# A change to a kernel

A Trainium2 kernel in raw Bass. Each change is traced through the code before it is run; then its result is given, and at the end why.

## The inputs

From the reference program:

~~~python
D_MODEL = 1024
BATCH = 1
SEQ = 256
DEPTH = 2
N_MIXERS = 2
N_A_LAYERS = (DEPTH + 1) // 2
N_B_LAYERS = DEPTH // 2
EPS = 1e-6
D_FF = ((8 * D_MODEL // 3 + 127) // 128) * 128
A_DK = 128
A_DV = 128
A_HEADS = D_MODEL // A_DK
A_CONV = 4
A_CHUNK = 64
B_HD = 64
B_HEADS = D_MODEL // B_HD
B_KV_HEADS = 4
B_WINDOW = 128
B_BLOCK = 128
DEPTH_2 = 1
HEAD_DIM = 64
ATTN_Q_HEADS = D_MODEL // (2 * HEAD_DIM)
ATTN_KV_HEADS = ATTN_Q_HEADS // 4
ATTN_GROUP = ATTN_Q_HEADS // ATTN_KV_HEADS
ATTN_WIDTH = ATTN_Q_HEADS * HEAD_DIM
KV_WIDTH = ATTN_KV_HEADS * HEAD_DIM
WINDOW = 128
BLOCK = 128
ROPE_THETA = 500000.0
ROT_DIM = HEAD_DIM // 4
RWKV_HEADS = D_MODEL // (2 * HEAD_DIM)
RWKV_WIDTH = RWKV_HEADS * HEAD_DIM
DECAY_RANK = 64
ICLR_RANK = 64
GATE_RANK = 128
N_BRANCH = 2
D_FF_2 = 4 * D_MODEL
PLE_DIM = 256
NORM_EPS = 1e-6
GN_EPS = 64e-5
O_Q = 0
O_K = O_Q + ATTN_WIDTH
O_V = O_K + KV_WIDTH
O_RWKV = O_V + KV_WIDTH
O_GATE = O_RWKV + RWKV_COLS
_drawn_inputs = setup_inputs
def setup_inputs(seed=0):
    out = dict(first_inputs(seed))
    for name, value in second_inputs(seed + 1).items():
        if name != "x":
            out[name + "_2"] = value
    return out
def setup_inputs(seed=0):
    import zlib
    import numpy as np
    out = dict(_drawn_inputs(seed))
    spreads = {}
    factors = {'ffn1_norm': 3.741,
     'ffn2_norm': 4.946,
     'a_out_norm': 4.998,
     'b_sinks': 8.577,
     'q_norm_2': 8.0,
     'k_norm_2': 8.0,
     'sink_2': 8.0,
     'w2_2': 4.435,
     'k_k_2': 4.038,
     'k_a_2': 3.266,
     'lnx_w_2': 3.857,
     'lnx_b_2': 8.0,
     'norm_ple_2': 26.328,
     'b_b_in': 6.519,
     'b_b_out': 6.877}
    for name, (base, spread) in spreads.items():
        noise = np.random.default_rng([zlib.crc32(name.encode()), seed]).standard_normal(out[name].shape)
        drawn = base * np.exp(spread * noise) if base else spread * noise
        out[name] = __import__('jax').numpy.asarray(drawn.astype(out[name].dtype))
    for name, factor in factors.items():
        out[name] = (out[name] * factor).astype(out[name].dtype)
    return out
~~~

## The kernel

This version passes the check below. Parts that the changes do not touch are left out, as marked.

~~~python
import numpy as np
import concourse.bass as bass
from concourse import mybir
F32 = mybir.dt.float32
F32R = mybir.dt.float32r
U32 = mybir.dt.uint32
ALU = mybir.AluOpType
ACT = mybir.ActivationFunctionType
AX = mybir.AxisListType
P = 128
T = 256
NB = T // P
D = 1024
KD = D // P
# ... lines 15 to 18 left out
EPS = 1e-6
# ... lines 20 to 34 left out
    where, cols = {}, 0
# ... lines 36 to 39 left out
CONST_AT, CONST_COLS = _places(CONST_PARTS)
# ... lines 41 to 59 left out
        for half in (0, 8):
# ... lines 61 to 83 left out
ROWS_A = {}
ROWS_B = {}
# ... lines 86 to 90 left out
        ROWS_A[name] = (at, n)
# ... lines 92 to 105 left out
PIECE_OF, FILL_OF, COUNT_OF = {}, {}, {}
# ... lines 107 to 125 left out
class Chain:
    def __init__(self, eng, sem):
        self.eng, self.sem, self.n, self.turn = eng, sem, 0, 0
    def __call__(self, ins):
        self.n += 1
        ins.then_inc(self.sem, 1)
# ... lines 132 to 149 left out
def build(nc, A, out, stop=None):
# ... lines 151 to 155 left out
    xT = fixed.take("xT", [P, KD, T])
    cst = fixed.take("cst", [P, CONST_COLS])
    msk = fixed.take("msk", [P, MASK_COLS], mybir.dt.uint8)
    cols = fixed.take("cols", [P, 2 * P])
    bcast = fixed.take("bcast", [P, 40])
    p_hi = fixed.take("p_hi", [P, 2, T], F32R)
    p_lo = fixed.take("p_lo", [P, 2, T], F32R)
    ba_raw = fixed.take("ba_raw", [P, KD, 16])
    small = fixed.take("small", [P, 64])
    scratch_at = fixed.at
    sq = fixed.take("sq", [P, KD, T])
    rstd = fixed.take("rstd", [P, T])
    full3 = fixed.take("full3", [P, 3, 2, T])
    h_at = fixed.at
    h_hi = fixed.take("h_hi", [P, KD, T], F32R)
    h_lo = fixed.take("h_lo", [P, KD, T], F32R)
# ... lines 172 to 186 left out
        a, b = CONST_AT[name]
        return cst[:, a:b]
    def mask8(name):
# ... lines 190 to 195 stand in the diff
    ident = constant("ident")
    ones = constant("ones")
    ones_head = constant("ones_head")
    eps_col = cst[:, CONST_AT["tiny"][0]:CONST_AT["tiny"][0] + 1]
    one_col = cst[:, CONST_AT["tiny"][0] + 3:CONST_AT["tiny"][0] + 4]
    D_ps = nc.alloc_psum_tensor("dense_ps", [P, 4, 512], F32)
    M_ps = nc.alloc_psum_tensor("mixer_ps", [P, 4, 512], F32)
    sems = {}
    def sem(name):
        if name not in sems:
            sems[name] = nc.alloc_semaphore(name)
        return sems[name]
# ... lines 208 to 211 left out
    lo_ready = sem("lo_ready")
    piece_used = sem("piece_used")
    half_filled = sem("half_filled")
# ... lines 215 to 220 stand in the diff
    rstd_ready = sem("rstd_ready")
    h_ready = sem("h_ready")
    h_rounded, cols_ready = sem("h_rounded"), sem("cols_ready")
# ... lines 224 to 229 left out
    gated = {"gu0": ("ffn1_w_gu", 0), "gu1": ("ffn2_w_gu", 0), "gu2": ("ffn1_w_gu", 1), "gu3": ("ffn2_w_gu", 1)}
    downs = {"down0": ("ffn1_w_down", 0), "down1": ("ffn2_w_down", 0), "down2": ("ffn1_w_down", 1),
             "down3": ("ffn2_w_down", 1)}
# ... lines 233 to 240 stand in the diff
               "ffn2": ["gu2", "down2"], "mixer_b": ["b_in", "b_out"], "ffn3": ["gu3", "down3"],
               "hybrid": ["in2", "up_attn", "up_rwkv", "out2"], "ffn4": ["ff1", "ff2"],
               "ple": ["ple", "ple_gate"]}
    jobs = [j for s in STAGES for j in jobs_of.get(s, [])]
# ... lines 245 to 258 stand in the diff
        chunk_of[j] = n_chunks
# ... lines 260 to 275 stand in the diff
        else:
            eng.wait_ge(piece_used, PIECE_OF[job] + pieces_of[job])
    HEAD_PIECES = [PIECE_OF["b_in"] + i for i in range(4)] + [PIECE_OF["in2"] + i for i in range(2)]
# ... lines 279 to 319 left out
    def banks(first, n, tensor=None):
# ... lines 321 to 325 left out
    a_graw, a_sq, a_ss, a_ln, a_rs, a_norm = (sem(f"a_{n}") for n in ("graw", "sq", "ss", "ln", "rs", "norm"))
# ... lines 327 to 346 left out
    def inverse_pe(pe, nt_of, x, xt, y, ready, batch, last, beside=lambda lv: None):
# ... lines 348 to 382 left out
    def inverse_act(act, y, batch, beside=lambda lv: None):
# ... lines 384 to 389 left out
    def inverse_dve(dve, nt_of, x, xt, batch, last, beside=lambda lv: None):
# ... lines 391 to 584 left out
        f0 = FILL_OF["a_in"]
# ... lines 586 to 588 left out
        def square(g, which):
            c = (2, 0)[which] + g
            act.wait_ge(a_silu, c + 1)
            act.activation(SQ_A[g][:, 4 * which:4 * which + 4, :], qkv[:, 4 * c:4 * c + 4, :], ACT.Square).then_inc(a_sq, 1)
# ... lines 593 to 714 left out
        f0 = FILL_OF["a_in"]
# ... lines 716 to 817 left out
        link(dve.scalar_tensor_tensor(out=gate(G_LOG), in0=gate(SOFT), scalar=-1.0, in1=over_free(small[:, 0:8], 2),
                                      op0=ALU.mult, op1=ALU.mult))
# ... lines 820 to 940 left out
    def att_masks_kept(act, masks):
        act.activation(masks["ident"][:, :], ident, ACT.Copy)
        for i, name in enumerate(masks["names"]):
            last = act.activation(masks["band"][:, i, :], constant(name), ACT.Copy)
        last.then_inc(att_mask, 1)
# ... lines 946 to 1038 left out
    def mixer_b_dve(dve, link, narrow, splits, split_act, before_norm, by_rms):
        f0 = FILL_OF["b_in"]
        def body(c, q):
            ps = D_ps[:, 2 * ((f0 + q) % 2):2 * ((f0 + q) % 2) + 2, :].rearrange("p a (k t) -> p (a k) t", t=T)
# ... lines 1043 to 1053 left out
        f0 = FILL_OF["b_out"]
        for e in range(2):
            wait_half(dve, "b_out", e)
            for k in range(4):
                ps = D_ps[:, 2 * ((f0 + e) % 2) + k // 2, T * (k % 2):T * (k % 2) + T]
# ... lines 1059 to 1066 left out
    gts = m.take("gts", [P, 16, T])
# ... lines 1068 to 1088 left out
    masks_c = {"ident": mm.take("ident_c", [P, P], F32R), "band": mm.take("band_c", [P, 2, T], F32R),
# ... lines 1090 to 1122 left out
    def y_c(i):
        return l_dec[:, 1, i, :]
    def y_sq(i):
# ... lines 1126 to 1131 stand in the diff
    mg_hi = m.take("mg_hi", [P, KD, T], F32R)
    mg_lo = m.take("mg_lo", [P, KD, T], F32R)
    rw_hi = m.take("rw_hi", [P, 4, T], F32R)
# ... lines 1135 to 1137 left out
    ple_gate = m.take("ple_gate", [P, KD, T])
# ... lines 1139 to 1145 left out
    c_sq, c_ss, c_rs, c_qk, c_rot, c_qkv, c_vturn = (sem(f"c_{n}") for n in ("sq", "ss", "rs", "qk", "rot", "qkv", "vturn"))
# ... lines 1147 to 1158 left out
    RT = 4
    def quarter_banks(n):
        return (M_ps if n % 2 == 0 else D_ps)[:, 2:4, :]
# ... lines 1162 to 1168 stand in the diff
    def hybrid_pe(pe, run_narrow, wide):
        f0 = FILL_OF["in2"]
        base_ = len(groups_b)
        scores, turned_, values = att_pe_steps(pe, groups_c, qk, qk, v_tok_c, buf_c, base_, masks_c, places_c(), 1)
# ... lines 1173 to 1178 left out
        def rates(part, d, to):
            p_ = slice(64 * part, 64 * part + 64)
            for i in range(4):
# ... lines 1182 to 1189 stand in the diff
            if (c, kt) == (3, 5):
                pe.wait_ge(c_qk, 1)
                five(constant("rotate"), qk).then_inc(c_rot, 1)
# ... lines 1193 to 1195 left out
            if 0 <= n < 4 and kt == 1:
                if n == 0:
                    pe.wait_ge(c_qkv, 1)
                    pe.wait_ge(att_mask, masks_c["at"])
# ... lines 1200 to 1213 left out
            if (c, kt) == (8, 6):
                pe.wait_ge(dense_drained, 2 + f0 + 8)
# ... lines 1216 to 1218 left out
        pe.wait_ge(dense_drained, 2 + f0 + COUNT_OF["in2"])
# ... lines 1220 to 1376 left out
        mean(RT - 1)
        wide("up_attn", ao_hi_c, ao_lo_c, None, lambda k: variance(RT - 1) if k == 0 else None)
# ... lines 1379 to 1385 stand in the diff
        for c, (a, b) in enumerate(Z_ROWS):
            pool.wait_ge(dense_drained, 2 + FILL_OF["in2"] + 2 + c)
            pool.tensor_tensor(zs[:, a:b, :], zp[:, a:b, 0:T], zp[:, a:b, 2:T + 2], ALU.add).then_inc(c_sum, 1)
# ... lines 1389 to 1395 left out
        pool.wait_ge(r_free, 1)
        pool.tensor_copy(x_r[:, :, :], over_mid(ident, 8))
# ... lines 1398 to 1404 stand in the diff
            a, b = Z_ROWS[part]
            act.wait_ge(c_sum, part + 1)
# ... lines 1407 to 1411 left out
        def rates(order, which, d, tensor, bank):
            act.wait_ge(c_lora, order)
            for i in range(4):
                last = act.activation((l_dec, a_lr)[which][:, d, i, :],
                                      tensor[:, bank + i // 2, T * (i % 2):T * (i % 2) + T], ACT.Sigmoid,
                                      bias=column(("w0_2", "a0_2")[which], 4 * d + i))
            last.then_inc(c_lsig, 1)
        def gates_(c):
# ... lines 1420 to 1426 stand in the diff
        splits(1)
        act.wait_ge(c_ss, 1)
        for i, (a, b) in enumerate([(0, 2), (2, 4), (4, 5)]):
            last = act.activation(sq[:, a:b, :].rearrange("p k t -> p (k t)"), M_ps[:, i, 0:T * (b - a)], ACT.Ln,
                                  bias=eps_col, scale=1.0 / 64)
        link(last)
        act.activation(sq[:, 0:5, :], sq[:, 0:5, :], ACT.Exp, scale=-0.5).then_inc(c_rs, 1)
# ... lines 1434 to 1465 left out
        act.activation(small_r[:, 32:40], small_r[:, 32:40], ACT.Exp, scale=DECAY_RATE).then_inc(r_dec, 1)
        def of_tile(name, i):
            at_ = (ROWS_A[name][0] if name in ROWS_A else P + ROWS_B[name][0]) + i
            return cols[:, at_:at_ + 1]
        def key_square(i):
            if i:
                act.wait_ge(r_ops, i)
            act.activation(kk_rs[:, :], z_row(1, i), ACT.Square, scale=of_tile("k_k_2", i)).then_inc(r_sqk, 1)
            act.activation(kd1[:, :, :], a_lr[:, :, i, :], ACT.Identity, scale=of_tile("k_a_2", i),
                           bias=small_r[:, 40 + i:41 + i]).then_inc(r_kd, 1)
        def key_root(i):
            act.wait_ge(r_ssm, i + 1)
            link(act.activation(kk_rs[:, :], kk_rs[:, :], ACT.Ln, scale=2.0 ** 24))
            act.activation(kk_rs[:, :], kk_rs[:, :], ACT.Exp, scale=-0.5,
                           bias=cst[:, CONST_AT["tiny"][0] + 2:CONST_AT["tiny"][0] + 3]).then_inc(r_rk, 1)
# ... lines 1481 to 1497 left out
        def y_root(i):
            act.wait_ge(r_var, i + 1)
            link(act.activation(y_sq(i), M_ps[:, 3, 0:T], ACT.Ln, scale=1.0 / 64,
                                bias=cst[:, CONST_AT["tiny"][0] + 1:CONST_AT["tiny"][0] + 2]))
            act.activation(y_sq(i), y_sq(i), ACT.Exp, scale=-0.5).then_inc(r_rv, 1)
        def inverse(i):
            more = i + 1 < RT
            def beside(lv):
# ... lines 1506 to 1533 left out
        act.wait_ge(dense_drained, 2 + FILL_OF["in2"] + COUNT_OF["in2"])
# ... lines 1535 to 1543 left out
    def hybrid_dve(dve, link, narrow, splits, split_act, by_rms):
        f0 = FILL_OF["in2"]
        def keep(c, q):
            ps = D_ps[:, 2 * ((f0 + q) % 2):2 * ((f0 + q) % 2) + 2, :].rearrange("p a (k t) -> p (a k) t", t=T)
            if c == 0:
                dve.tensor_tensor(qk[:, 0:4, :], ps, by_rms(4), ALU.mult).then_inc(dense_drained, 1)
            elif c == 1:
                dve.tensor_tensor(qk[:, 4, :], ps[:, 0, :], rstd[:, :], ALU.mult)
                dve.tensor_tensor(v_c[:, 0, :], ps[:, 1, :], rstd[:, :], ALU.mult)
                dve.tensor_tensor(zp[:, 0:2, 1:T + 1], ps[:, 2:4, :], by_rms(2), ALU.mult).then_inc(dense_drained, 1)
            else:
                dve.tensor_tensor(zp[:, 4 * c - 6:4 * c - 2, 1:T + 1], ps, by_rms(4),
                                  ALU.mult).then_inc(dense_drained, 1)
# ... lines 1557 to 1559 left out
        def drained(c):
# ... lines 1561 to 1564 left out
            ps = D_ps[:, 2 * ((f0 + c) % 2):2 * ((f0 + c) % 2) + 2, :].rearrange("p a (k t) -> p (a k) t", t=T)
            dve.tensor_tensor(gts[:, 4 * c - 20:4 * c - 16, :], ps, by_rms(4), ALU.mult).then_inc(dense_drained, 1)
# ... lines 1567 to 1572 left out
            if part == 3:
                last.then_inc(c_shift, 1)
        mu = ROWS_A["shift_mu_2"][0]
# ... lines 1576 to 1585 stand in the diff
        dve.scalar_tensor_tensor(out=qk[:, 0:4, :], in0=qk[:, 0:4, :], scalar=column("q_norm_2"), in1=sq[:, 0:4, :],
                                 op0=ALU.mult, op1=ALU.mult)
        dve.scalar_tensor_tensor(out=qk[:, 4, :], in0=qk[:, 4, :], scalar=column("k_norm_2"), in1=sq[:, 4, :],
# ... lines 1589 to 1619 left out
        both = small_r[:, 16:32].rearrange("p (c b) -> p c b", b=2)
        dve.tensor_tensor(small_r[:, 32:40], both[:, :, 0], both[:, :, 1], ALU.add)
        k_a = ROWS_A["k_a_2"][0]
        dve.tensor_scalar(small_r[:, 40:44], cols[:, k_a:k_a + 4], -1.0, 1.0, ALU.mult, ALU.add).then_inc(r_free, 1)
        def of_tile(name, i):
            at_ = (ROWS_A[name][0] if name in ROWS_A else P + ROWS_B[name][0]) + i
# ... lines 1626 to 1632 left out
        def scans(i):
            if i:
                dve.wait_ge(r_ex, i)
            for d in range(2):
                for b in range(NB):
                    at_ = 16 + 2 * (4 * d + i) + b
# ... lines 1639 to 1781 left out
        def product_of(job, e):
            acc = M_ps if job == "up_rwkv" else D_ps
            pair = 2 * ((FILL_OF[job] + e) % 2)
            return acc[:, pair:pair + 2, :].rearrange("p a (k t) -> p (a k) t", t=T)
        split_act(zs[:, 0:2, :], rw_hi[:, 0:2, :], rw_lo[:, 0:2, :]).then_inc(r_split, 1)
        split_act(zs[:, 2:4, :], rw_hi[:, 2:4, :], rw_lo[:, 2:4, :]).then_inc(r_split, 1)
        splits(1)
        dve.wait_ge(r_split, 2)
        for e in range(2):
            wait_half(dve, "up_attn", e)
            k4 = slice(4 * e, 4 * e + 4)
            dve.tensor_tensor(merged[:, k4, :], product_of("up_attn", e), gts[:, k4, :], ALU.mult).then_inc(dense_drained, 1)
        splits(2)
        dve.wait_ge(dense_drained, 2 + FILL_OF["up_attn"] + 2)
        for e in range(2):
            wait_half(dve, "up_rwkv", e)
            for k in (4 * e, 4 * e + 2):
                k2 = slice(k, k + 2)
                ins = dve.tensor_tensor(branch[:, k2, :], product_of("up_rwkv", e)[:, k % 4:k % 4 + 2, :],
                                        gts[:, 8 + k:10 + k, :], ALU.mult)
                if k % 4:
                    ins.then_inc(dense_drained, 1)
                    dve.wait_ge(dense_drained, 2 + FILL_OF["up_rwkv"] + e + 1)
# ... lines 1805 to 1807 left out
                split_act(merged[:, k2, :], mg_hi[:, k2, :], mg_lo[:, k2, :]).then_inc(m_ready, 1)
# ... lines 1809 to 1811 left out
    def ple_act(act, link, splits):
        splits(5)
        f0 = FILL_OF["ple_gate"]
        for e in range(2):
            wait_half(act, "ple_gate", e)
            ps = D_ps[:, 2 * ((f0 + e) % 2):2 * ((f0 + e) % 2) + 2, :].rearrange("p a (k t) -> p (a k) t", t=T)
# ... lines 1818 to 1829 stand in the diff
            link(dve.tensor_tensor(ple_gate[:, k4, :], ple_gate[:, k4, :], ple_out[:, k4, :], ALU.mult))
            dve.tensor_tensor(xT[:, k4, :], xT[:, k4, :], ple_gate[:, k4, :], ALU.add).then_inc(x_final, 1)
    with nc.Block() as block:
        @block.sync
        def _(sp):
# ... lines 1835 to 1850 left out
            def load_gated(job):
# ... lines 1852 to 1858 left out
                first = 1 if p0 == 0 else 0
# ... lines 1860 to 1900 left out
            def load_rows(names_, loaded=in_loaded):
# ... lines 1902 to 1905 left out
                count = 0
                for name in names_:
                    which, at, n = rows_of(name)
# ... lines 1909 to 1919 left out
                    if name in ("q_norm_2", "k_norm_2"):
                        for s in range(2):
                            sp.dma_start(rows[at:at + 1, which, 64 * s:64 * s + 64], A[name]).then_inc(in_loaded, 16)
# ... lines 1923 to 1928 left out
                    sp.dma_start(rows[at:at + n, which, :], flat.rearrange("(r e) -> r e", e=P)).then_inc(loaded, 16)
# ... lines 1930 to 1959 left out
        def _(pe):
# ... lines 1961 to 1964 left out
            def narrow(job):
                p0, f0 = PIECE_OF[job], FILL_OF[job]
                h0 = h_before(stage_of[job])
                def chunk(j, turn, first=False, beside=lambda c, r: None):
                    pair = (f0 + j) % 2
                    pe.wait_ge(dense_drained, f0 + j + 1 + 2 * turn)
                    for r in range(2):
                        p = p0 + 2 * j + r
                        pe.wait_ge(lo_ready, p + 1 + 4 * turn)
                        for k in range(4):
                            kt = 4 * r + k
                            if first and kt % 2 == 0:
                                pe.wait_ge(h_ready, h0 + kt // 2 + 1)
                            for nt in range(4):
                                def part(w):
                                    return w[:, p % 2, 512 * k + P * nt:512 * k + P * nt + P]
                                o = D_ps[:, 2 * pair + nt // 2, T * (nt % 2):T * (nt % 2) + T]
                                last = three(o, part(w_hi), part(w_lo), h_hi[:, kt, :], h_lo[:, kt, :],
                                             start=kt == 0 and nt % 2 == 0, stop=kt == KD - 1 and nt % 2 == 1)
# ... lines 1984 to 1990 stand in the diff
            def run_narrow(job, beside=None, after_two=lambda: None):
                n = COUNT_OF[job]
# ... lines 1993 to 2002 left out
                    chunk(done, t)
                    chunk(done + 1, t)
# ... lines 2005 to 2015 stand in the diff
                    if ready:
                        pe.wait_ge(ready[0], ready[1] + r + 1)
                    final = r == n - 1
                    order = [(k, nt) for k in range(2) for nt in range(8)]
                    if final:
                        order = [(k, nt) for nt in range(8) for k in range(2)]
                    for k, nt in order:
                        kt = 2 * r + k
                        pair = (f0 + nt // 4) % 2
                        o = acc[:, 2 * pair + nt % 4 // 2, T * (nt % 2):T * (nt % 2) + T]
                        w0 = 1024 * k + P * nt
                        last = three(o, w_hi[:, p % 2, w0:w0 + P], w_lo[:, p % 2, w0:w0 + P],
                                     mh[:, kt, :], ml[:, kt, :],
                                     start=kt == 0 and nt % 2 == 0, stop=kt == 2 * n - 1 and nt % 2 == 1)
                        if final and k == 1 and nt == 3:
# ... lines 2031 to 2044 stand in the diff
            for k in (0, 4):
                for b in range(NB):
# ... lines 2047 to 2050 left out
            def rest_turned():
                pe.wait_ge(in_loaded, 16 * IN_DMAS - 16)
                pe.wait_ge(x_ready, 1)
# ... lines 2054 to 2059 left out
            for s in STAGES[1:-1]:
# ... lines 2061 to 2066 left out
                elif s == "mixer_a":
                    mixer_a_pe(pe, run_narrow, wide)
                elif s == "mixer_b":
                    mixer_b_pe(pe, run_narrow, wide)
# ... lines 2071 to 2078 stand in the diff
                for k in range(4 * e, 4 * e + 4):
                    for b in range(NB):
                        last = pe.transpose(M_ps[:, 2 * e + b, P * (k % 4):P * (k % 4) + P],
                                            xT[:, k, P * b:P * b + P], ident)
# ... lines 2083 to 2098 stand in the diff
                elif s == "mixer_a":
                    mixer_a_pool(pool)
                elif s == "hybrid":
                    hybrid_pool(pool)
        @block.scalar
        def _(act):
            link = Chain(act, sem("act_chain"))
# ... lines 2106 to 2120 left out
            def splits(n):
                n = min(n, n_pieces - ahead[0])
                def turn(t):
                    for q in range(4):
                        split_hi(t, q)
                repeat(act, n // 4, turn)
                ahead[0] += n // 4 * 4
                for _ in range(n % 4):
                    split_hi()
                    ahead[0] += 1
# ... lines 2131 to 2165 left out
                    ahead[0] += 2
            def norm(stage):
                n = NORM[stage]
# ... lines 2169 to 2181 stand in the diff
                        name, c0 = NORM_COL[stage]
                        if stage == "ffn0" and half:
                            act.wait_ge(dense_drained, 2)
                        for k in range(4 * half, 4 * half + 4):
# ... lines 2186 to 2204 stand in the diff
                    splits(1)
            act.preload_act_table_set(LN_EXP)
            splits(1)
            act.wait_ge(start_turned, 2)
            act.activation(xT[:, 4:8, :], D_ps[:, :, 0:T], ACT.Copy).then_inc(dense_drained, 2)
            for s in STAGES[1:-1]:
                norm(s)
                if s in ("ffn0", "ffn1", "ffn2", "ffn3", "ffn4"):
# ... lines 2213 to 2217 left out
                    def body_relu(c):
# ... lines 2219 to 2224 left out
                        last.then_inc(dense_drained, 1)
                        act.wait_ge(dense_drained, 2 + f0 + c + 1)
                        for b in range(2):
                            act.activation(act2[:, b, :, :], act2[:, b, :, :], ACT.Square).then_inc(act_ready, 1)
# ... lines 2229 to 2248 left out
        def _(dve):
            link = Chain(dve, sem("dve_chain"))
            ahead = [0]
            def split_lo(turn=0, q=0):
# ... lines 2253 to 2262 left out
                dve.tensor_tensor(w_lo[:, p % 2, :], raw[:, p % RAW_SLOTS, :], w_hi[:, p % 2, :].bitcast(F32),
                                  ALU.subtract).then_inc(lo_ready, 1)
            def splits(n):
                n = min(n, n_pieces - ahead[0])
                def turn(t):
                    for q in range(4):
                        split_lo(t, q)
                repeat(dve, n // 4, turn)
                ahead[0] += n // 4 * 4
                for _ in range(n % 4):
                    split_lo()
                    ahead[0] += 1
# ... lines 2275 to 2310 left out
            def split_act(full, hi, lo):
                link(dve.tensor_copy(hi, full))
                return dve.tensor_tensor(lo, full, hi.bitcast(F32), ALU.subtract)
            def times_w(stage, halves=(0, 1)):
                name, c0 = NORM_COL[stage]
                turn_ = [st for st in STAGES if st in LATE_SCALE].index(stage)
                for j in [2 * e + i for e in halves for i in range(2)]:
                    dve.wait_ge(h_rounded, 4 * turn_ + j + 1)
                    for k in (2 * j, 2 * j + 1):
# ... lines 2320 to 2357 stand in the diff
                dve.wait_ge(dense_drained, 2 + fill_before(stage) + e + 1)
                times_w(stage, (e,))
            def next_stage(s):
                return STAGES[STAGES.index(s) + 1]
            def residual(job, scale):
                f0 = FILL_OF[job]
                for e in range(2):
                    pair = 2 * ((f0 + e) % 2)
                    wait_half(dve, job, e)
# ... lines 2367 to 2372 stand in the diff
                        before_norm(next_stage(stage_of[job]), e)
            def by_rms(n):
                return over_mid(rstd[:, :], n)
            dve.wait_ge(start_turned, 1)
            n0 = ROWS_A["ffn1_norm"][1]
            dve.tensor_copy(cols[:, 0:n0], M_ps[:, 2, T:T + n0]).then_inc(cols_ready, 1)
            dve.tensor_copy(xT[:, 0:4, :], M_ps[:, :, 0:T]).then_inc(x_ready, 1)
            dve.wait_ge(x_ready, 1)
            dve.wait_ge(cols_ready, 1)
# ... lines 2382 to 2385 left out
            def rest_kept():
                dve.wait_ge(start_turned, 3)
                dve.tensor_copy(cols[:, n0:N_ROWS_A], M_ps[:, 2, T + n0:T + N_ROWS_A])
                dve.tensor_copy(cols[:, P:P + N_ROWS_B], M_ps[:, 3, T:T + N_ROWS_B]).then_inc(cols_ready, 1)
# ... lines 2390 to 2400 stand in the diff
                    up, down = jobs_of[s]
                    f0, c0 = FILL_OF[up], chunk_of[up]
                    def body(c, q):
# ... lines 2404 to 2406 left out
                        dve.tensor_tensor(full2[:, q, :, :], upper, by_rms(2), ALU.mult).then_inc(dense_drained, 1)
                        dve.wait_ge(dense_drained, 2 + f0 + c + 1)
# ... lines 2409 to 2411 left out
                        split_act(full2[:, q, :, :], g_hi[:, k, :], g_lo[:, k, :]).then_inc(g_ready, 1)
                    def body_square(c):
                        for b in range(2):
# ... lines 2415 to 2417 left out
                            split_act(full2[:, b, :, :], g_hi[:, k, :], g_lo[:, k, :]).then_inc(g_ready, 1)
# ... lines 2419 to 2440 left out
            if STAGES[-2] != "ple":
                dve.wait_ge(dense_drained, 2 + FILL_OF[jobs[-1]] + 2)
# ... lines 2443 to 2462 left out
~~~

## The check

Each version is built for the chip and then run in the instruction-level simulator with its race detector on. The run must end, and the outputs must be finite and agree with the reference within bounds. A version can fail by a data race, a semaphore race, a deadlock, NaN or inf, wrong values, a read of memory that it has not written, or a refusal by the build. The simulator fills memory that was never written with NaN and refuses most reads of bytes that still belong to an earlier tile. The race detector takes semaphore waits and drains, with what follows from them, as order. Queue order serves between TensorE's matmuls and transposes, except in the row-tile case below; on another engine it does not order a compute instruction's write after an earlier compute instruction's read, whatever the distance. It also counts as data races, when nothing orders them, two engines on one PSUM bank and 32-partition quadrant, reads included; two matmuls from different row tiles of one tiling mode into one bank and quadrant; and two Pool instructions in which different Q7 cores both read or both write the same 16 partitions, the cores being counted from each operand's start partition. A wait on an engine's compute instruction covers its earlier compute instructions. Most reads of SBUF or PSUM bytes last written under another tensor's name are refused, padding included.

## Change 1, to the kernel above

~~~diff
--- before.py
+++ after.py
@@ -190,6 +190,8 @@
         a, b = MASK_AT[name]
         return msk[:, a:b]
     def column(name, i=0):
+        if name == "both":
+            return small[:, 48 + i:49 + i]
         if name in ROWS_A:
             return cols[:, ROWS_A[name][0] + i:ROWS_A[name][0] + i + 1]
         return cols[:, P + ROWS_B[name][0] + i:P + ROWS_B[name][0] + i + 1]
@@ -215,6 +217,8 @@
     dense_drained = sem("dense_drained")
     sq_ready = sem("sq_ready")
     sq_folded = sem("sq_folded")
+    sq_half = sem("sq_half")
+    norm_mixed = sem("norm_mixed")
     sq_summed = sem("sq_summed")
     gate_scaled = sem("gate_scaled")
     ss_ready = sem("ss_ready")
@@ -233,8 +237,8 @@
     others = {"a_in": "a_w_in", "a_out": "a_w_out", "b_in": "b_w_in", "b_out": "b_w_out", "in2": "w_in_2",
               "up_attn": "w_up_attn_2", "up_rwkv": "w_up_rwkv_2", "out2": "w_out_2", "ff1": "w_ff1_2",
               "ff2": "w_ff2_2", "ple": "w_ple_2", "ple_gate": "w_ple_gate_2"}
-    STAGES = ["start", "ffn0", "mixer_a", "ffn1", "ffn2", "mixer_b", "ffn3", "final_norm", "hybrid",
-              "ffn4", "ple", "finish"]
+    STAGES = ["start", "ffn0", "mixer_a", "ffn1", "ffn2", "mixer_b", "ffn3", "hybrid", "ffn4",
+              "ple", "finish"]
     if stop:
         STAGES = STAGES[:STAGES.index(stop) + 1] + ["finish"]
     jobs_of = {"ffn0": ["gu0", "down0"], "mixer_a": ["a_in", "a_out"], "ffn1": ["gu1", "down1"],
@@ -245,14 +249,14 @@
     kind_of = {n: k for n, k, _ in JOBS}
     pieces_of = {n: 2 * c if k == "narrow" else c for n, k, c in JOBS}
     n_pieces = PIECE_OF[jobs[-1]] + pieces_of[jobs[-1]] if jobs else 0
-    NORM = {"ffn0": 0, "mixer_a": 1, "ffn1": 2, "ffn2": 3, "mixer_b": 4, "ffn3": 5, "final_norm": 6,
-            "hybrid": 7, "ffn4": 8, "ple": 9}
+    NORM = {"ffn0": 0, "mixer_a": 1, "ffn1": 2, "ffn2": 3, "mixer_b": 4, "ffn3": 5, "hybrid": 6,
+            "ffn4": 8, "ple": 9}
     NORM_COL = {"ffn0": ("ffn1_norm", 0), "mixer_a": ("mix_norm", 0), "ffn1": ("ffn2_norm", 0),
                 "ffn2": ("ffn1_norm", 8), "mixer_b": ("mix_norm", 8), "ffn3": ("ffn2_norm", 8),
-                "final_norm": ("final_norm", 0), "hybrid": ("norm_mix_2", 0), "ffn4": ("norm_ffn_2", 0),
+                "hybrid": ("both", 0), "ffn4": ("norm_ffn_2", 0),
                 "ple": ("norm_ple_2", 0)}
     BEFORE = {"mixer_a": "down0", "ffn1": "a_out", "ffn2": "down1", "mixer_b": "down2", "ffn3": "b_out",
-              "final_norm": "down3", "ffn4": "out2", "ple": "ff2"}
+              "hybrid": "down3", "ffn4": "out2", "ple": "ff2"}
     chunk_of = {}
     n_chunks = 0
     for j in ("gu0", "gu1", "gu2", "gu3", "ff1"):
@@ -260,16 +264,20 @@
         n_chunks += COUNT_OF[j]
     LATE_SCALE = [s for s in STAGES if s in ("ffn0", "ffn1", "ffn2", "mixer_b", "ffn3", "hybrid", "ffn4")]
     SPLIT_AHEAD = LATE_SCALE + ["mixer_a"]
+    FOLDED = [n for s in STAGES if s in LATE_SCALE for n in ([6, 7] if s == "hybrid" else [NORM[s]])]
+    SQ_BEFORE = {}
+    count = 0
+    for s in STAGES[1:-1]:
+        SQ_BEFORE[s] = count
+        count += 4 if s == "hybrid" else 2 if s in LATE_SCALE else 1
     stage_of = {j: s for s, js in jobs_of.items() for j in js}
     wide_jobs = [n for n, k, _ in JOBS if k == "wide"]
     x_ready = sem("x_ready")
     x_final = sem("x_final")
-    def x_ready_at(stage):
-        return 1 if stage == "ffn0" else 2
     def fill_before(stage):
         return FILL_OF[BEFORE[stage]] if stage in BEFORE else None
     def h_before(stage):
-        return 4 * (NORM[stage] - (NORM[stage] > NORM["final_norm"]))
+        return 4 * (NORM[stage] - (NORM[stage] > NORM["hybrid"]))
     def wait_half(eng, job, e):
         if e == 0:
             eng.wait_ge(half_filled, wide_jobs.index(job) + 1)
@@ -1126,6 +1134,8 @@
         return a_lr[:, 0, i, :]
     def bonus(i):
         return a_lr[:, 1, i, :]
+    sq_w = gts[:, 0:8, :]
+    rs_x, eps_x, mean_w = full3[:, 0, 0, :], full3[:, 0, 1, :], full3[:, 1, 0, :]
     m = Map(nc, arena + 16 * T * 4, end)
     merged = m.take("merged", [P, KD, T])
     branch = m.take("branch", [P, KD, T])
@@ -1162,7 +1172,7 @@
     def z_row(k, i):
         return zs[:, 4 * k + i, :]
     def load_lora(act):
-        act.wait_ge(x_ready, 2)
+        act.wait_ge(dense_drained, 2 + FILL_OF["in2"])
         act.dma_start(lora[0:64, :, :], A["w2_2"][0].rearrange("d r c -> r d c")).then_inc(lora_loaded, 16)
         act.dma_start(lora[64:128, :, :], A["a2_2"][0].rearrange("d r c -> r d c")).then_inc(lora_loaded, 16)
         act.dma_start(g2w[:, :], A["g2_2"][0]).then_inc(lora_loaded, 16)
@@ -1182,8 +1192,17 @@
                 last = pe.matmul(to[:, i // 2, T * (i % 2):T * (i % 2) + T], lora[p_, d, P * i:P * i + P],
                                  zs[p_, 12, :], start=True, stop=True)
             last.then_inc(c_lora, 1)
+        def norms():
+            first = 2 * FOLDED.index(6)
+            for which, src in enumerate((sq, sq_w)):
+                pe.wait_ge(sq_summed, first + 2 * which + 2)
+                o = M_ps[:, 0, T * which:T * which + T]
+                pe.matmul(o, ones, src[:, 0, :], start=True, stop=False)
+                pe.matmul(o, ones, src[:, 4, :], start=False, stop=True).then_inc(ss_ready, 1)
         def beside_input(c, kt):
             n = c - 4
+            if (c, kt) == (1, 1):
+                norms()
             if (c, kt) == (2, 6):
                 pe.wait_ge(c_sq, 1)
                 five(ones_head, sq).then_inc(c_ss, 1)
@@ -1379,7 +1398,7 @@
         wide("up_rwkv", rw_hi, rw_lo, (r_split, 0))
         wide("out2", mg_hi, mg_lo, (m_ready, 0))
     def hybrid_pool(pool):
-        pool.wait_ge(x_ready, 2)
+        pool.wait_ge(dense_drained, 2 + FILL_OF["in2"])
         pool.memset(zp[:, :, 0:1], 0.0)
         pool.memset(zp[:, :, T + 1:T + 2], 0.0).then_inc(c_edge, 1)
         pool.wait_ge(c_edge, 1)
@@ -1398,7 +1417,6 @@
         pool.tensor_copy(xt_r[:, :, :], over_mid(ident, 8)).then_inc(r_init, 1)
     def hybrid_act(act, link, narrow, splits):
         load_lora(act)
-        att_masks_kept(act, masks_c)
         f0, p0 = FILL_OF["in2"], PIECE_OF["in2"]
         weights, turned_kept = att_act_steps(act, groups_c, small_c, buf_c, len(groups_b), places_c())
         def rows_scaled(part):
@@ -1420,7 +1438,15 @@
             act.wait_ge(dense_drained, 2 + f0 + 5 + c + 1)
             g4 = gts[:, 4 * c:4 * c + 4, :]
             act.activation(g4, g4, ACT.Sigmoid)
-        splits(2)
+        splits(1)
+        act.wait_ge(ss_ready, NORM["hybrid"] + 1)
+        link(act.activation(rs_x[:, :], M_ps[:, 0, 0:T], ACT.Ln, bias=eps_col, scale=1.0 / D))
+        act.activation(rs_x[:, :], rs_x[:, :], ACT.Exp, scale=-0.5).then_inc(rstd_ready, 1)
+        act.wait_ge(norm_mixed, 1)
+        link(act.activation(rstd[:, :], mean_w[:, :], ACT.Ln))
+        act.activation(rstd[:, :], rstd[:, :], ACT.Exp, scale=-0.5).then_inc(rstd_ready, 1)
+        att_masks_kept(act, masks_c)
+        splits(1)
         splits(2)
         act.wait_ge(dense_drained, 2 + f0 + 2)
         act.activation(sq[:, 0:5, :], qk[:, :, :], ACT.Square).then_inc(c_sq, 1)
@@ -1576,10 +1602,19 @@
         dve.tensor_scalar(small[:, 16:16 + ZT], cols[:, mu:mu + ZT], 0.5, None, ALU.mult)
         dve.tensor_scalar(small[:, 32:32 + ZT], cols[:, mu:mu + ZT], -1.0, 1.0, ALU.mult, ALU.add).then_inc(c_mu, 1)
         splits(1)
+        dve.wait_ge(rstd_ready, NORM["hybrid"] + 1)
+        dve.wait_ge(ss_ready, NORM["hybrid"] + 2)
+        link(dve.tensor_scalar(eps_x, M_ps[:, 0, 0:T], EPS / D, EPS * EPS, ALU.mult, ALU.add))
+        dve.scalar_tensor_tensor(out=mean_w, in0=M_ps[:, 0, T:2 * T], scalar=1.0 / D, in1=eps_x, op0=ALU.mult,
+                                 op1=ALU.add).then_inc(norm_mixed, 1)
+        dve.wait_ge(rstd_ready, NORM["hybrid"] + 2)
         drained(0)
         splits(1)
         splits(1)
         drained(1)
+        for k in range(KD):
+            dve.scalar_tensor_tensor(out=xT[:, k, :], in0=xT[:, k, :], scalar=column("final_norm", k), in1=rs_x,
+                                     op0=ALU.mult, op1=ALU.mult)
         splits(1)
         splits(1)
         dve.wait_ge(c_rs, 1)
@@ -1818,12 +1853,14 @@
             act.activation(ple_gate[:, 4 * e:4 * e + 4, :], ps, ACT.Sigmoid).then_inc(p_gate, 1)
     def ple_dve(dve, link, splits, norm):
         f0 = FILL_OF["ple"]
+        norm("ple")
+        splits(2)
         for e in range(2):
             wait_half(dve, "ple", e)
-            ps = D_ps[:, 2 * ((f0 + e) % 2):2 * ((f0 + e) % 2) + 2, :].rearrange("p a (k t) -> p (a k) t", t=T)
+            ps = M_ps[:, 2 * ((f0 + e) % 2):2 * ((f0 + e) % 2) + 2, :].rearrange("p a (k t) -> p (a k) t", t=T)
             dve.tensor_copy(ple_out[:, 4 * e:4 * e + 4, :], ps).then_inc(dense_drained, 1)
-        norm("ple")
-        splits(4)
+        splits(2)
+        dve.wait_ge(dense_drained, 2 + f0 + 2)
         for e in range(2):
             dve.wait_ge(p_gate, e + 1)
             k4 = slice(4 * e, 4 * e + 4)
@@ -1984,7 +2021,7 @@
                             if k < 3:
                                 beside(j, kt)
                         last.then_inc(piece_used, 1)
-                        if first and r and stage_of[job] in LATE_SCALE:
+                        if first and r and stage_of[job] in LATE_SCALE and job != "in2":
                             norm(stage_of[job])
                         beside(j, 4 * r + 3)
                 return chunk
@@ -2005,11 +2042,11 @@
                 repeat(pe, (n - done) // 2, turn)
                 for c in range(done + (n - done) // 2 * 2, n):
                     chunk(c, 0)
-            def wide(job, mh, ml, ready=None, beside=lambda k: None):
+            def wide(job, mh, ml, ready=None, beside=lambda k: None, midway=lambda: None):
                 p0, f0, n = PIECE_OF[job], FILL_OF[job], COUNT_OF[job]
-                acc = M_ps if job == "up_rwkv" else D_ps
-                if job != "up_rwkv":
-                    pe.wait_ge(dense_drained, f0 if job == "out2" else f0 + 2)
+                acc = M_ps if job in ("up_rwkv", "ple") else D_ps
+                if job not in ("up_rwkv", "ple"):
+                    pe.wait_ge(dense_drained, f0 if job in ("out2", "ple_gate") else f0 + 2)
                 for r in range(n):
                     p = p0 + r
                     pe.wait_ge(lo_ready, p + 1)
@@ -2031,14 +2068,27 @@
                             last.then_inc(half_filled, 1)
                         if not final and k == 0 and nt == 7:
                             beside(kt)
+                        if final and k == 1 and nt == 3:
+                            midway()
                     last.then_inc(piece_used, 1)
                     beside(2 * r + 1)
             def norm(stage):
                 if stage == "ffn0":
                     pe.wait_ge(const_loaded, 16)
-                pe.wait_ge(sq_summed, 2 * NORM[stage] + 2)
-                pe.matmul(M_ps[:, 0, 0:T], ones, sq[:, 0, :], start=True, stop=False)
-                pe.matmul(M_ps[:, 0, 0:T], ones, sq[:, 4, :], start=False, stop=True).then_inc(ss_ready, 1)
+                if stage in LATE_SCALE:
+                    pe.wait_ge(sq_summed, 2 * FOLDED.index(NORM[stage]) + 2)
+                    pe.matmul(M_ps[:, 0, 0:T], ones, sq[:, 0, :], start=True, stop=False)
+                    pe.matmul(M_ps[:, 0, 0:T], ones, sq[:, 4, :], start=False, stop=True).then_inc(ss_ready, 1)
+                    return
+                o = (D_ps if stage == "ple" else M_ps)[:, 0, 0:T]
+                for half in range(2):
+                    if half == 0:
+                        pe.wait_ge(sq_ready, SQ_BEFORE[stage] + 1)
+                    else:
+                        pe.wait_ge(sq_half, 1 + (stage == "ple"))
+                    for k in range(4 * half, 4 * half + 4):
+                        last = pe.matmul(o, ones, sq[:, k, :], start=k == 0, stop=k == KD - 1)
+                last.then_inc(ss_ready, 1)
             pe.wait_ge(x_loaded, 16 * (NB + 2))
             n0 = ROWS_A["ffn1_norm"][1]
             pe.transpose(M_ps[:, 2, T:T + n0], rows[0:n0, 0, :], ident[0:n0, 0:n0])
@@ -2071,8 +2121,7 @@
                 elif s == "hybrid":
                     hybrid_pe(pe, run_narrow, wide)
                 elif s == "ple":
-                    wide("ple", p_hi, p_lo)
-                    norm(s)
+                    wide("ple", p_hi, p_lo, midway=lambda: norm(s))
                     wide("ple_gate", h_hi, h_lo, (h_ready, h_before("ple")))
             for e in range(2):
                 pe.wait_ge(x_final, e + 1)
@@ -2083,16 +2132,21 @@
                 last.then_inc(out_turned, 1)
         @block.gpsimd
         def _(pool):
+            def folded(s, src, n, before):
+                at_ = 2 * FOLDED.index(n)
+                for half in range(2):
+                    pool.wait_ge(sq_ready, before + half + 1)
+                    k = 4 * half
+                    pool.tensor_tensor(src[:, k:k + 2, :], src[:, k:k + 2, :], src[:, k + 2:k + 4, :],
+                                       ALU.add).then_inc(sq_folded, 1)
+                    pool.wait_ge(sq_folded, at_ + half + 1)
+                    pool.tensor_tensor(src[:, k, :], src[:, k, :], src[:, k + 1, :], ALU.add).then_inc(sq_summed, 1)
             pool.wait_ge(const_loaded, 16)
             for s in STAGES[1:-1]:
-                n = NORM[s]
-                for half in range(2):
-                    pool.wait_ge(sq_ready, 2 * n + half + 1)
-                    k = 4 * half
-                    pool.tensor_tensor(sq[:, k:k + 2, :], sq[:, k:k + 2, :], sq[:, k + 2:k + 4, :],
-                                       ALU.add).then_inc(sq_folded, 1)
-                    pool.wait_ge(sq_folded, 2 * n + half + 1)
-                    pool.tensor_tensor(sq[:, k, :], sq[:, k, :], sq[:, k + 1, :], ALU.add).then_inc(sq_summed, 1)
+                if s in LATE_SCALE:
+                    folded(s, sq, NORM[s], SQ_BEFORE[s])
+                if s == "hybrid":
+                    folded(s, sq_w, 7, SQ_BEFORE[s] + 2)
                 if s == "ffn0":
                     pool.wait_ge(mask_loaded, 16)
                     pool.tensor_copy(msk[:, :], mask_f32[:, :]).then_inc(mask_kept, 1)
@@ -2169,13 +2223,13 @@
                 fill = fill_before(stage)
                 late = stage in LATE_SCALE
                 if stage in ("ffn0", "mixer_a"):
-                    act.wait_ge(cols_ready, 1 + (stage == "mixer_a"))
+                    act.wait_ge(cols_ready, 1 + 2 * (stage == "mixer_a"))
                 def square(half):
                     act.activation(sq[:, 4 * half:4 * half + 4, :], xT[:, 4 * half:4 * half + 4, :],
                                    ACT.Square).then_inc(sq_ready, 1)
                 for half in range(2):
                     if fill is None:
-                        act.wait_ge(x_ready, x_ready_at(stage))
+                        act.wait_ge(x_ready, 1)
                     else:
                         act.wait_ge(dense_drained, 2 + fill + half + 1)
                     if late:
@@ -2186,19 +2240,27 @@
                             ins = act.activation(h_hi[:, k, :], xT[:, k, :], ACT.Copy, scale=column(name, c0 + k))
                             if k % 2:
                                 ins.then_inc(h_rounded, 1)
-                    else:
-                        square(half)
+                    elif half == 0:
+                        square(0)
                     if half == 0 and stage in BEFORE or stage == "ffn0" and half == 0:
                         splits(1)
                 if late:
                     square(0)
                     square(1)
                     splits(1)
+                if stage == "hybrid":
+                    for k in range(KD):
+                        ins = act.activation(sq_w[:, k, :], xT[:, k, :], ACT.Square, scale=column("final_norm", k))
+                        if k % 4 == 3:
+                            ins.then_inc(sq_ready, 1)
                 act.preload_act_table_set(LN_EXP)
+                if stage == "hybrid":
+                    return
                 if stage == "ffn0":
                     act.wait_ge(const_loaded, 16)
                 act.wait_ge(ss_ready, n + 1)
-                link(act.activation(rstd[:, :], M_ps[:, 0, 0:T], ACT.Ln, bias=eps_col, scale=1.0 / D))
+                link(act.activation(rstd[:, :], (D_ps if stage == "ple" else M_ps)[:, 0, 0:T], ACT.Ln, bias=eps_col,
+                                    scale=1.0 / D))
                 act.activation(rstd[:, :], rstd[:, :], ACT.Exp,
                                scale=-1.0 if stage == "ffn4" else -0.5).then_inc(rstd_ready, 1)
                 if stage == "mixer_a":
@@ -2320,38 +2382,24 @@
                         last = dve.scalar_tensor_tensor(out=h_lo[:, k, :], in0=xT[:, k, :], scalar=column(name, c0 + k),
                                                         in1=h_hi[:, k, :].bitcast(F32), op0=ALU.mult, op1=ALU.subtract)
                     last.then_inc(h_ready, 1)
-            def norm(stage, to_h=True):
+            def norm(stage):
                 n = NORM[stage]
                 name, c0 = NORM_COL[stage]
                 if stage in LATE_SCALE:
                     splits(1)
+                if stage == "hybrid":
+                    return
                 dve.wait_ge(rstd_ready, n + 1)
                 if stage in LATE_SCALE:
                     return
-                if not to_h:
-                    for k in range(KD):
-                        last = dve.scalar_tensor_tensor(out=xT[:, k, :], in0=xT[:, k, :], scalar=column(name, c0 + k),
-                                                        in1=rstd[:, :], op0=ALU.mult, op1=ALU.mult)
-                    last.then_inc(x_ready, 1)
-                    dve.wait_ge(x_ready, x_ready_at("hybrid"))
-                    return
-                for j in range(6):
-                    last = None
-                    if j >= 2:
-                        i = j - 2
-                        dve.tensor_tensor(h_lo[:, 2 * i:2 * i + 2, :], full3[:, i % 3, :, :],
-                                          h_hi[:, 2 * i:2 * i + 2, :].bitcast(F32),
-                                          ALU.subtract).then_inc(h_ready, 1)
-                    if j < 4:
-                        for k in (2 * j, 2 * j + 1):
-                            last = dve.scalar_tensor_tensor(out=full3[:, j % 3, k % 2, :], in0=xT[:, k, :],
-                                                            scalar=column(name, c0 + k), in1=rstd[:, :],
-                                                            op0=ALU.mult, op1=ALU.mult)
-                    if 1 <= j < 5:
-                        i = j - 1
-                        last = dve.tensor_copy(h_hi[:, 2 * i:2 * i + 2, :], full3[:, i % 3, :, :])
-                    if last is not None:
-                        link(last)
+                for i in range(4):
+                    for k in (2 * i, 2 * i + 1):
+                        last = dve.scalar_tensor_tensor(out=full3[:, i % 3, k % 2, :], in0=xT[:, k, :],
+                                                        scalar=column(name, c0 + k), in1=rstd[:, :],
+                                                        op0=ALU.mult, op1=ALU.mult)
+                    link(last)
+                    k2 = slice(2 * i, 2 * i + 2)
+                    split_act(full3[:, i % 3, :, :], h_hi[:, k2, :], h_lo[:, k2, :]).then_inc(h_ready, 1)
                 if stage == "mixer_a":
                     splits(1)
             def before_norm(stage, e):
@@ -2367,6 +2415,9 @@
                     x2 = xT[:, 4 * e:4 * e + 4, :].rearrange("p k t -> p (k t)")
                     dve.scalar_tensor_tensor(out=x2, in0=D_ps[:, pair:pair + 2, :].rearrange("p a n -> p (a n)"),
                                              scalar=scale, in1=x2, op0=ALU.mult, op1=ALU.add).then_inc(dense_drained, 1)
+                    if e and next_stage(stage_of[job]) in ("mixer_a", "ple"):
+                        dve.wait_ge(dense_drained, 2 + f0 + 2)
+                        dve.tensor_tensor(sq[:, 4:8, :], xT[:, 4:8, :], xT[:, 4:8, :], ALU.mult).then_inc(sq_half, 1)
                     if e:
                         splits(1)
                     if next_stage(stage_of[job]) in LATE_SCALE:
@@ -2390,11 +2441,13 @@
                 link(dve.tensor_copy(full3[:, 0, :, :], M_ps[:, 1, :].rearrange("p (k t) -> p k t", t=T)))
                 link(split_act(full3[:, 0, :, :], p_hi[:, :, :], p_lo[:, :, :]))
                 dve.wait_ge(cols_ready, 2)
+                w1, w2 = ROWS_A["final_norm"][0], ROWS_A["norm_mix_2"][0]
+                dve.tensor_tensor(small[:, 48:48 + KD], cols[:, w1:w1 + KD], cols[:, w2:w2 + KD],
+                                  ALU.mult).then_inc(cols_ready, 1)
+                dve.wait_ge(cols_ready, 3)
             for s in STAGES[1:-1]:
-                if s == "hybrid":
-                    times_w(s)
                 if s != "ple":
-                    norm(s, s != "final_norm")
+                    norm(s)
                 if s == "mixer_a":
                     dve.wait_ge(mask_kept, 1)
                 if s in ("ffn0", "ffn1", "ffn2", "ffn3", "ffn4"):
~~~

### Trace

1. The diff, hunk by hunk.
- `column("both")`: `small[:, 48:56]`.
- New semaphores `sq_half`, `norm_mixed`.
- `STAGES` loses `final_norm`; `NORM` has hybrid 6, ffn4 8, ple 9; `NORM_COL` and `BEFORE` follow.
- `FOLDED`, `SQ_BEFORE` are new; `h_before` compares with hybrid; `x_ready_at` goes.
- `sq_w` is `gts[:, 0:8, :]`; `rs_x`, `eps_x`, `mean_w` are slices of `full3`.
- `load_lora` and `hybrid_pool` wait on `dense_drained`.
- `norms()` on PE at chunk 1, kt 1: two groups in `M_ps` bank 0, `ss_ready` twice.
- `hybrid_act`: masks moved; Ln/Exp into `rs_x`, then into `rstd`.
- `hybrid_dve`: `eps_x`, `mean_w`, later the scaling of `xT`.
- ple: `wide` uses `M_ps`, the norm goes to `D_ps` bank 0 at `midway`.
- PE `norm`: folded sums for late stages, eight matmuls otherwise.
- Pool `folded`; ACT `norm` adds the `sq_w` squares and returns for hybrid.
- DVE `norm` loop, `sq_half` squares, the `both` product.

2. Counts of `ss_ready`. ffn0, mixer_a, ffn1, ffn2, mixer_b and ffn3 give one each: 6. Hybrid's `norms()` gives 7 and 8; ffn4 waits for n+1 = 9 and ple for 10. `rstd_ready` runs the same way: 7 (`rs_x`), 8 (`rstd`), 9, 10. `h_before`: hybrid 24 after six stages of four, ffn4 4*(8-1) = 28, ple 32. All agree.

3. `sq_ready` and `sq_summed`. `SQ_BEFORE` is ffn0 0, mixer_a 2, ffn1 3, ffn2 5, mixer_b 7, ffn3 9, hybrid 11, ffn4 15, ple 17. Mixer_a and ple add one on ACT (`elif half == 0: square(0)`); the other half comes through `sq_half`, 1 then 2. `FOLDED` is [0, 2, 3, 4, 5, 6, 7, 8], so hybrid starts at 2*5 = 10: `norms()` waits 12, then 14, and ffn4 waits 16. Pool gives two per `folded` call. Consistent.

4. Is the combined formula right? With S the sum of x² and W the sum of (x·w1)², the second norm's scale times the first is 1/sqrt(W/D + eps·(S/D + eps)). The code sets `eps_x` = S·EPS/D + EPS², and `mean_w` = W/D + `eps_x`. The exponent is -0.5. The product w1·w2 is `both`, made before `wait_ge(cols_ready, 3)`. The values agree.

5. Could chunk 1 starve, since `drained(0)` waits for `rstd_ready` 8, which needs `norms()` in chunk 1? Chunk 1 fills the other pair of banks, so it needs no drain of chunk 0. Its kt 1 lies in the third piece. DVE splits one after the residual's second half, one in `norm("hybrid")` and one before the new waits: three. ACT splits one at half 0, one after the squares and one at the head of `hybrid_act`: three. `norms()` can be reached, and the wait closes.

6. Who orders the new write of `xT` after its readers? ACT's `sq_w` squares read `xT`; they feed `sq_ready`, Pool, `sq_summed` and PE, and DVE waits `ss_ready` 8. DVE's own `times_w` reads end in `h_ready`, which PE has taken for all kt in chunk 0 before `norms()`. So the scaling is ordered behind them. `rs_x` is covered by `dve.wait_ge(rstd_ready, NORM["hybrid"] + 1)`.

7. Is `sq_w` over `gts` safe? ACT writes it after `wait_ge(dense_drained, 2 + fill + half + 1)` for both halves of `down3`, so the down matmuls are over. PE reads it in chunk 1, and `gts` is next written from chunk 5's drain, which lies behind PE's later chunk. What else the arena holds there is in left-out lines. Nothing printed breaks it.

8. PSUM bank 0 of `M_ps` in the hybrid norm. The PE lines are, for which = 0, 1: `pe.wait_ge(sq_summed, first + 2 * which + 2)`, `o = M_ps[:, 0, T * which:T * which + T]`, two matmuls, `then_inc(ss_ready, 1)`. Both groups lie in one 2 KiB bank, columns 0-255 and 256-511, on all 128 partitions. The second group's `start=True` clears only bits, and the first group is already complete, so the data survive.

9. Does any wait keep ACT out of that bank while the second group is written? ACT runs `act.wait_ge(ss_ready, NORM["hybrid"] + 1)`, that is 7, met by the first group alone. It then reads `M_ps[:, 0, 0:T]` in the Ln. PE, after group 0, waits only for `sq_summed` 14 and then writes `M_ps[:, 0, T:2T]`. `sq_summed` 14 comes from Pool's `folded(s, sq_w, 7, ...)`, whose waits are `sq_ready` 14 and 15 and its own `sq_folded`.

10. Can that chain lead back to ACT's Ln? `sq_ready` 14 and 15 come from the `sq_w` squares in ACT's `norm`, which are issued before the Ln, not after it. PE has no wait on `rstd_ready` inside `norms()`. In the other direction, the Ln does not wait for `ss_ready` 8. So neither access is ordered before the other.

11. Do the disjoint columns excuse it? No. The Trainium skill's PSUM page says two engines on one bank and 32-partition quadrant collide whether they touch the same bytes or disjoint columns, TensorE writes against ScalarE reads included. The stated check counts exactly that as a data race. DVE's two reads of the bank are ordered: they wait for `rstd_ready` 7, behind the Ln, and for `ss_ready` 8, behind the second group. Only the ACT read against PE's second group is open.

12. The moved masks. `att_masks_kept` now follows the last Exp; PE waits for `att_mask` at chunk 4, so no cycle follows. Whether `masks_c` lies over `full3` is in left-out lines; no claim rests on it.

13. ple. The norm matmuls write `D_ps` bank 0 after `sq_half` 2, which DVE raises after `dense_drained` passes `ff2`'s last drain. `ple` fills `M_ps`, and DVE drains it there. `ple_gate` reuses `D_ps` after `h_ready`, which follows ACT's `rstd`. No second fault shows in these lines.

14. Weighing. Counts, algebra and waits for progress hold. The ACT Ln on `M_ps` bank 0 and PE's second `norms()` group on the same bank and quadrants have no order on any schedule, since no wait joins them. That is met in the hybrid stage, before ffn4 and ple. The forecast is a data race by PSUM bank conflict.

Verdict before the run: it fails with a data race (chance of passing: 6 in 100).

### Result

The version failed with a data race.

~~~text
PsumBankConflict: PSUM bank conflict (core 0): Activation READ(mixer_ps) and the earlier PE WRITE(mixer_ps) both use PSUM bank 4, partitions 0-31, and nothing orders them: the earlier instruction is PE instruction #8853 and engine Activation is only synchronized with PE instructions through #8851.
Prior Instruction I-8320 :  PE Matmult out=[dt.float32@mixer_ps_set+256:[[2048, 128], [1, 256]]] in=[dt.float32@gts_114_set+1024:[[4096, 128], [1, 256]], dt.float32@cst_53_set+128:[[2180, 128], [1, 128]]] start_tensor_calc=False stop_tensor_calc=True tile_size=(128, 128) tile_position=(0, 0)  update:S[ss_ready]++1
Current Instruction I-13750 : ACT Activation wait:S[ss_ready]>=7 out=[dt.float32@full3_63_set:[[1536, 128], [1, 256]]] in=[dt.float32@mixer_ps_set:[[2048, 128], [1, 256]], dt.float32@cst_53_set+2176:[[2180, 128], [1, 1]], 0.0009765625, 0] func=ActivationFunctionType.Ln  update:S[act_chain]++1
~~~

## Trying a fix

Steps 8 to 11 found it. The earlier PE instruction #8853 is the second `norms()` group's matmul from `gts`; the Ln into `full3` waits for `ss_ready` 7, ordering PE only through #8851. Both use PSUM bank 4. Waiting for 8 orders them without claiming another bank.

~~~diff
--- before.py
+++ after.py
@@ -1440,5 +1440,5 @@
             act.activation(g4, g4, ACT.Sigmoid)
         splits(1)
-        act.wait_ge(ss_ready, NORM["hybrid"] + 1)
+        act.wait_ge(ss_ready, NORM["hybrid"] + 2)
         link(act.activation(rs_x[:, :], M_ps[:, 0, 0:T], ACT.Ln, bias=eps_col, scale=1.0 / D))
         act.activation(rs_x[:, :], rs_x[:, :], ACT.Exp, scale=-0.5).then_inc(rstd_ready, 1)
~~~

`ss_ready` 8 follows both groups, so the Ln reads a bank that PE has left; the DVE reads still follow the Ln through `rstd_ready` 7. No cycle arises: the `sq_w` squares precede the Ln on ACT, and `norms()` needs no `rstd_ready`. No count or space changes. The remaining risk is a later fault hidden by this one, in the moved masks, the scaling of `xT` or ple. Chance of passing: 82 in 100.

The patched version passed the check.

The run confirms that waiting for `ss_ready` 8 cures the fault and closes no cycle; the later stages also passed, and the patched version was not run on a chip. Given the shared bank, it adds no more order than needed. It gives up any overlap of the Ln with the second group. PE could instead wait for `rstd_ready` 7 between its groups, which no run tested.

## Why change 1 failed

The deciding rule is the check's: two engines on one PSUM bank and quadrant need an order, whichever columns they use. Earlier stages run a single norm group per `ss_ready` wait, so their Ln follows the whole of that norm's sum.

A chip is exposed as well: by the Trainium skill's PSUM page an overlap in time raises `PSUM_COLLISION` and mostly corrupts the read. Whether the two overlap on a chip is not run.

The trace in hindsight. Steps 8 to 11 decided it.

Step 13 is false in "The norm matmuls write `D_ps` bank 0 after `sq_half` 2". Only k = 4 to 7 wait for that. k = 0 to 3 wait for `sq_ready` 17 + 1 = 18, which ACT raises after the first half of `ff2` is drained. Which banks that half used depends on `FILL_OF["ff2"]`, left out. The patched version keeps these lines and raised nothing there.

The failing run settles part of step 5: PE had reached `norms()`. The patched run shows that the wait closes. Step 7 (the arena under `gts`) and step 12 (`masks_c`) rested partly on left-out lines; the patched version raised no fault there.

To carry over. When a change puts a second matmul group into a PSUM bank whose first group another engine reads on an intermediate semaphore count, check that the read is ordered against the second group as well. Disjoint columns of the bank do not excuse the pair; different 32-partition quadrants do.
